# Bidirectional SSD layer, bidirectional gated linear attention layer, final RMS norm

A Trainium2 kernel in Tile, and a series of changes to it. Each change is traced through the code, then its result is given.

The kernel holds 512 tokens of width 1024 in four residual tiles `h`, normalises and transposes them into `uh` and `ul`, and multiplies by streamed weights that `Weights` loads and splits into high and low parts, three TensorE matmuls per product. The first layer runs eight groups: `proj_group` projects and convolves group g while the generator `scan_group` works through group g-1 in 128-token chunks, both directions merged into one weight tile per chunk. The second layer runs four heads, builds both directions' attention blocks in `att_part`, and ends in `proj_out` with the final norm. ScalarE does the activations and nearly all copies, VectorE the elementwise work and scans, GpSimd the small norm arithmetic and some DMAs. Semaphores derived from the recorded accesses of each tile order the engines, and a tag's slot is rewritten only after every access to its earlier tile.

## The inputs

The reference program's inputs, by name, type and shape:

~~~text
x: float32 [1, 512, 1024]
ssd_norm: float32 [1, 1024]
ssd_w_in: float32 [1, 1024, 6208]
ssd_conv_w: float32 [1, 5, 4096]
ssd_conv_b: float32 [1, 4096]
ssd_dt_bias: float32 [1, 2, 32]
ssd_a_log: float32 [1, 2, 32]
ssd_d: float32 [1, 32]
ssd_gnorm: float32 [1, 2048]
ssd_w_out: float32 [1, 2048, 1024]
gla_norm: float32 [1, 1024]
gla_w_in: float32 [1, 1024, 5152]
gla_w_gate: float32 [1, 2, 16, 512]
gla_b_gate: float32 [1, 2, 512]
gla_onorm: float32 [1, 512]
gla_w_out: float32 [1, 2048, 1024]
hy_norm: float32 [0, 1024]
hy_w_in: float32 [0, 1024, 8192]
hy_conv_w: float32 [0, 3, 6144]
hy_conv_b: float32 [0, 6144]
hy_ffn_w_in: float32 [0, 33, 64]
hy_ffn_b_in: float32 [0, 64]
hy_ffn_w_hid: float32 [0, 2, 64, 64]
hy_ffn_b_hid: float32 [0, 2, 64]
hy_ffn_freq: float32 [0, 3, 64]
hy_ffn_w_out: float32 [0, 64, 8192]
hy_d: float32 [0, 2, 2048]
hy_w_out: float32 [0, 2048, 1024]
ml_norm: float32 [0, 1024]
ml_w_in: float32 [0, 1024, 6160]
ml_conv_w: float32 [0, 5, 2048]
ml_conv_b: float32 [0, 2048]
ml_w_q: float32 [0, 4, 512, 256]
ml_w_k: float32 [0, 4, 512, 256]
ml_w_v: float32 [0, 4, 512, 512]
ml_gate_b: float32 [0, 2, 2, 4]
ml_skip: float32 [0, 4, 512]
ml_onorm: float32 [0, 512]
ml_w_out: float32 [0, 2048, 1024]
final_norm: float32 [1024]
~~~

## The kernel

This version passes the check below.

~~~python
from contextlib import ExitStack
import numpy as np
import concourse.bacc as bacc
import concourse.bass as bass
import concourse.tile as tile
from concourse import bass_utils, mybir
from concourse.masks import make_identity
F32 = mybir.dt.float32
F32R = mybir.dt.float32r
U8 = mybir.dt.uint8
AF = mybir.ActivationFunctionType
ALU = mybir.AluOpType
P = 128
L = 512
NT = 4
D = 1024
KD = 8
DI = 2048
EPS = 1e-6
G = 8
X0 = 2048
B0 = 4096
C0 = 5120
DT0 = 6144
GH = 4
GQ0 = 0
GK0 = 512
GV0 = 1024
GZ0 = 3072
GL0 = 5120
RAW_BUFS = 3
SPL_BUFS = 3
LOOK_RAW = 2
LOOK_SPL = 2
class Weights:
    def __init__(self, nc, pool):
        self.nc, self.pool = nc, pool
        self.specs = []
        self.raw = {}
        self.spl = {}
        self.pos = 0
        self.n_raw = 0
        self.n_spl = 0
    def add(self, src, shape, scale=None, pad=None):
        self.specs.append((src, shape, scale, pad))
    def _load(self, i):
        src, (a, b), scale, pad = self.specs[i]
        raw = self.pool.tile([P, 1024], F32, tag="wraw", name=f"wraw{i}", bufs=RAW_BUFS)
        v = raw[:, : a * b].rearrange("p (a b) -> p a b", a=a)
        if pad is None:
            self.nc.sync.dma_start(v, src)
        else:
            self.nc.gpsimd.memset(raw[:, : a * b], 0.0)
            for dst0, s in zip(pad, src):
                self.nc.sync.dma_start(v[:, :, dst0 : dst0 + s.shape[-1]], s)
        self.raw[i] = v
    def _split(self, i):
        nc = self.nc
        _, (a, b), scale, _ = self.specs[i]
        raw = self.raw.pop(i)
        hi = self.pool.tile([P, 1024], F32R, tag="whi", name=f"whi{i}", bufs=SPL_BUFS)
        lo = self.pool.tile([P, 1024], F32R, tag="wlo", name=f"wlo{i}", bufs=SPL_BUFS)
        vh = hi[:, : a * b].rearrange("p (a b) -> p a b", a=a)
        vl = lo[:, : a * b].rearrange("p (a b) -> p a b", a=a)
        if scale is None:
            nc.scalar.copy(vh, raw)
            nc.vector.tensor_tensor(out=vl, in0=raw, in1=vh.bitcast(F32), op=ALU.subtract)
        else:
            for j in range(a):
                g = scale[:, j : j + 1]
                nc.scalar.mul(vh[:, j], raw[:, j], g)
                nc.vector.scalar_tensor_tensor(
                    out=vl[:, j], in0=raw[:, j], scalar=g, in1=vh[:, j].bitcast(F32), op0=ALU.mult, op1=ALU.subtract
                )
        self.spl[i] = (vh, vl)
    def load_ahead(self):
        while self.n_raw < len(self.specs) and self.n_raw <= self.pos + LOOK_RAW:
            self._load(self.n_raw)
            self.n_raw += 1
    def next(self):
        n = len(self.specs)
        while self.n_spl < n and self.n_spl <= self.pos + LOOK_SPL:
            while self.n_raw <= self.n_spl:
                self._load(self.n_raw)
                self.n_raw += 1
            self._split(self.n_spl)
            self.n_spl += 1
        self.load_ahead()
        i = self.pos
        self.pos += 1
        return self.spl.pop(i)
def build(tc, I, out, dbg=None):
    nc = tc.nc
    ctx = ExitStack()
    dbg = dbg or {}
    def dump(name, ap):
        if name in dbg:
            nc.sync.dma_start(dbg[name], ap)
    with ctx:
        cp = ctx.enter_context(tc.tile_pool(name="cp", bufs=1))
        dr = ctx.enter_context(tc.tile_pool(name="dr", bufs=1, space=bass.MemoryType.DRAM))
        ps = ctx.enter_context(tc.tile_pool(name="ps", bufs=1, space=bass.MemoryType.PSUM))
        W = Weights(nc, cp)
        setup = ExitStack()
        ip = setup.enter_context(tc.tile_pool(name="ip", bufs=1))
        def mmb(name):
            return ps.tile([P, 512], F32, tag="mm", name=name, bufs=4)
        def wkb(name):
            return ps.tile([P, 512], F32, tag="wk", name=name, bufs=3)
        def cbb(name):
            return ps.tile([P, 512], F32, tag="cb", name=name, bufs=1)
        def mm3(pt, a, b, first, last):
            nc.tensor.matmul(pt, lhsT=a[0], rhs=b[0], start=first, stop=False)
            nc.tensor.matmul(pt, lhsT=a[0], rhs=b[1], start=False, stop=False)
            nc.tensor.matmul(pt, lhsT=a[1], rhs=b[0], start=False, stop=last)
        def split(hi, lo, src):
            nc.scalar.copy(hi, src)
            nc.vector.tensor_tensor(out=lo, in0=src, in1=hi.bitcast(F32), op=ALU.subtract)
        w_in1, w_out1 = I["ssd_w_in"][0], I["ssd_w_out"][0]
        w_in2, w_out2 = I["gla_w_in"][0], I["gla_w_out"][0]
        h = [cp.tile([P, D], F32, name=f"h{t}") for t in range(NT)]
        nrow = ip.tile([1, D], F32, name="nrow")
        nc.scalar.dma_start(nrow, I["ssd_norm"])
        for t in range(NT):
            nc.sync.dma_start(h[t], I["x"][0, t * P : (t + 1) * P, :])
        nbc2 = cp.tile([P, D], F32, name="nbc2")
        dsk = cp.tile([P, 32], F32, name="dsk")
        stA = ip.tile([P, P], F32, name="stA")
        stB = ip.tile([94, P], F32, name="stB")
        nc.gpsimd.memset(stB, 0.0)
        def small_loads():
            cw = I["ssd_conv_w"][0].rearrange("j (a b) -> j a b", b=P)
            nc.sync.dma_start(stB[92:93, 0:64], I["ssd_dt_bias"].rearrange("o d h -> o (d h)"))
            nc.sync.dma_start(stB[93:94, 0:64], I["ssd_a_log"].rearrange("o d h -> o (d h)"))
            nc.sync.dma_start(stB[0:32], cw[4])
            nc.sync.dma_start(stB[32:64], I["ssd_conv_b"][0].rearrange("(a b) -> a b", b=P))
            nc.sync.dma_start(stB[64:80], I["ssd_gnorm"][0].rearrange("(a b) -> a b", b=P))
            nc.sync.dma_start(stB[80:84], I["gla_onorm"][0].rearrange("(a b) -> a b", b=P))
            nc.sync.dma_start(stB[84:92], I["gla_b_gate"][0].rearrange("d (a b) -> (d a) b", b=P))
            nc.sync.dma_start(stA, cw[0:4].rearrange("j a b -> (j a) b"))
        idn = cp.tile([P, P], F32, name="idn")
        make_identity(nc, idn)
        one = cp.tile([P, P], F32, name="one")
        nc.vector.memset(one, 1.0)
        nhalf = cp.tile([P, 1], F32, name="nhalf")
        nc.vector.memset(nhalf, -0.5)
        ge = cp.tile([P, P], F32, name="ge")
        nc.gpsimd.affine_select(
            out=ge, in_=one, pattern=[[1, P]], compare_op=ALU.is_ge, fill=0.0, base=0, channel_multiplier=-1
        )
        rmf = cp.tile([P, L], F32, name="rmf")
        nc.vector.memset(rmf, 1.0)
        rmb = cp.tile([P, L], F32, name="rmb")
        nc.vector.memset(rmb, 1.0)
        nc.vector.memset(rmf.rearrange("p (c l) -> p c l", l=P)[:, :, 0:1], 0.0)
        nc.vector.memset(rmb.rearrange("p (c l) -> p c l", l=P)[:, :, P - 1 : P], 0.0)
        colA = cp.tile([P, P], F32, name="colA")
        colB = cp.tile([P, 94], F32, name="colB")
        def columns():
            pt = wkb("ptc")
            nc.tensor.transpose(pt[:, 0:94], stB, idn[0:94, 0:94])
            nc.tensor.transpose(pt[:, P : 2 * P], stA, idn)
            nc.scalar.mul(colB[:, 0:64], pt[:, 0:64], 0.5)
            nc.scalar.copy(colB[:, 64:94], pt[:, 64:94])
            nc.scalar.mul(colA, pt[:, P : 2 * P], 0.5)
        gnT, onT, bgT = colB[:, 64:80], colB[:, 80:84], colB[:, 84:92]
        dtbias, alog = colB[0:64, 92:93], colB[0:64, 93:94]
        def cwt(j, a):
            return colA[:, j * 32 + a : j * 32 + a + 1] if j < 4 else colB[:, a : a + 1]
        def cbias(a):
            return colB[:, 32 + a : 33 + a]
        def chan(w, c0, n=P):
            W.add(w[:, c0 : c0 + n].rearrange("(k p) f -> p k f", p=P), (KD, n))
        def tokm(w, c0):
            for kk in range(4):
                W.add(w[kk * 256 : (kk + 1) * 256, c0 : c0 + 512].rearrange("(k p) f -> p k f", p=P), (2, 512))
        def outw(w, r0, scale):
            for hf in range(2):
                for kk in range(2):
                    W.add(
                        w[r0 + kk * 256 : r0 + (kk + 1) * 256, hf * 512 : (hf + 1) * 512].rearrange(
                            "(k p) f -> p k f", p=P
                        ),
                        (2, 512),
                        scale=scale[:, kk * 2 : kk * 2 + 2],
                    )
        for g in range(G):
            if g % 2 == 0:
                tokm(w_in1, (g // 2) * 512)
            if g == 0:
                chan(w_in1, DT0, 64)
            chan(w_in1, B0 + g * P)
            chan(w_in1, C0 + g * P)
            chan(w_in1, X0 + g * 256)
            chan(w_in1, X0 + g * 256 + P)
            if g in (3, 5):
                outw(w_out1, (g // 2 - 1) * 512, gnT[:, 2 * (g - 3) : 2 * (g - 3) + 4])
        outw(w_out1, 2 * 512, gnT[:, 8:12])
        outw(w_out1, 3 * 512, gnT[:, 12:16])
        tokm(w_in2, GV0)
        W.add(
            [w_in2[:, GL0 + 16 * d : GL0 + 16 * (d + 1)].rearrange("(k p) f -> p k f", p=P) for d in range(2)],
            (KD, 64),
            pad=(0, 32),
        )
        for hd in range(GH):
            chan(w_in2, GQ0 + hd * P)
            chan(w_in2, GK0 + hd * P)
            if hd:
                outw(w_out2, (hd - 1) * 512, onT)
            tokm(w_in2, GZ0 + hd * 512)
            if hd + 1 < GH:
                tokm(w_in2, GV0 + (hd + 1) * 512)
        outw(w_out2, 3 * 512, onT)
        uh = cp.tile([P, KD, L], F32R, name="uh")
        ul = cp.tile([P, KD, L], F32R, name="ul")
        def rms(dst, ss, mul, add):
            nc.gpsimd.tensor_scalar(out=dst, in0=ss, scalar1=mul, scalar2=add, op0=ALU.mult, op1=ALU.add)
            nc.gpsimd.tensor_tensor(out=dst, in0=dst, in1=nhalf, op=ALU.pow)
        def norm_T(t, nb, xn):
            sa, sb, sc, rs = (cp.tile([P, 1], F32, tag=f"n{i}", name=f"n{i}", bufs=2) for i in range(4))
            hv = [h[t][:, i * 512 : (i + 1) * 512] for i in range(2)]
            xv = [xn[:, i * 512 : (i + 1) * 512] for i in range(2)]
            nc.scalar.activation(xv[0], hv[0], AF.Square, accum_out=sa)
            nc.gpsimd.tensor_scalar(out=sc, in0=sa, scalar1=1.0 / D, scalar2=EPS, op0=ALU.mult, op1=ALU.add)
            nc.scalar.activation(xv[1], hv[1], AF.Square, accum_out=sb)
            nc.gpsimd.tensor_scalar(out=rs, in0=sb, scalar1=1.0 / D, scalar2=sc, op0=ALU.mult, op1=ALU.add)
            nc.gpsimd.tensor_tensor(out=rs, in0=rs, in1=nhalf, op=ALU.pow)
            for hf in range(2):
                nc.vector.scalar_tensor_tensor(
                    out=xv[hf], in0=hv[hf], scalar=rs, in1=nb[hf], op0=ALU.mult, op1=ALU.mult
                )
                pt = wkb("ptn")
                for k in range(4):
                    nc.tensor.transpose(pt[:, k * P : (k + 1) * P], xv[hf][:, k * P : (k + 1) * P], idn)
                v = pt.rearrange("p (k l) -> p k l", k=4)
                sl = (slice(None), slice(hf * 4, hf * 4 + 4), slice(t * P, (t + 1) * P))
                split(uh[sl], ul[sl], v)
        def proj_ch(m=P):
            wh, wl = W.next()
            pt = mmb("pch")
            for k in range(KD):
                mm3(pt[0:m], (wh[:, k], wl[:, k]), (uh[:, k], ul[:, k]), k == 0, k == KD - 1)
            return pt
        def proj_tok(step=lambda: None):
            pts = [mmb(f"ptk{t}") for t in range(NT)]
            for kk in range(4):
                if kk:
                    step()
                wh, wl = W.next()
                for t in range(NT):
                    sl = slice(t * P, (t + 1) * P)
                    for j in range(2):
                        k = 2 * kk + j
                        mm3(pts[t], (uh[:, k, sl], ul[:, k, sl]), (wh[:, j], wl[:, j]), k == 0, k == KD - 1)
            return pts
        def proj_out(yts, step=lambda: None, done=lambda t, hf: None):
            for hf in range(2):
                pts = [mmb(f"po{t}") for t in range(NT)]
                for kk in range(2):
                    if hf or kk:
                        step()
                    wh, wl = W.next()
                    for t in range(NT):
                        for j in range(2):
                            k = 2 * kk + j
                            mm3(pts[t], yts(k, t), (wh[:, j], wl[:, j]), k == 0, k == 3)
                for t in range(NT):
                    hs = h[t][:, hf * 512 : (hf + 1) * 512]
                    nc.vector.tensor_tensor(out=hs, in0=hs, in1=pts[t], op=ALU.add)
                    done(t, hf)
        nbp = [mmb(f"nb{i}") for i in range(2)]
        for i in range(2):
            nc.tensor.matmul(
                nbp[i], lhsT=one[0:1], rhs=nrow[:, i * 512 : (i + 1) * 512], start=True, stop=True
            )
        W.load_ahead()
        for t in range(NT):
            norm_T(t, [b for b in nbp], ip.tile([P, D], F32, tag="xn", name=f"xn{t}", bufs=2))
        small_loads()
        nc.gpsimd.dma_start(dsk, I["ssd_d"][0].partition_broadcast(P))
        nc.gpsimd.dma_start(nbc2, I["gla_norm"][0].partition_broadcast(P))
        columns()
        dump("uh", uh.bitcast(F32))
        setup.close()
        with tc.tile_pool(name="sp", bufs=1, reuse_waits="tile") as sp:
            TM = {}
            def dt_part():
                pt = proj_ch(64)[0:64]
                def tl(n):
                    return sp.tile([64, L], F32, tag=n, name="d" + n, bufs=4 if n == "xw" else 2)
                v, e, s, q, r = (tl(n) for n in ("th", "et", "wt", "t2", "xw"))
                nc.scalar.activation(v, pt, AF.Identity, bias=dtbias)
                nc.scalar.activation(e, v, AF.Abs)
                nc.scalar.activation(e, e, AF.Exp, scale=-1.0)
                nc.vector.tensor_scalar(out=s, in0=e, scalar1=2.0, scalar2=None, op0=ALU.add)
                nc.vector.reciprocal(s, s)
                nc.vector.tensor_tensor(out=s, in0=s, in1=e, op=ALU.mult)
                nc.vector.tensor_tensor(out=q, in0=s, in1=s, op=ALU.mult)
                nc.vector.tensor_scalar(
                    out=r, in0=q, scalar1=2.0 / 13, scalar2=2.0 / 11, op0=ALU.mult, op1=ALU.add
                )
                nc.vector.tensor_tensor(out=r, in0=r, in1=q, op=ALU.mult)
                for c in (9, 7, 5, 3):
                    nc.vector.scalar_tensor_tensor(
                        out=r, in0=r, scalar=2.0 / c, in1=q, op0=ALU.add, op1=ALU.mult
                    )
                nc.vector.scalar_tensor_tensor(out=r, in0=r, scalar=2.0, in1=s, op0=ALU.add, op1=ALU.mult)
                nc.vector.scalar_tensor_tensor(out=v, in0=v, scalar=0.0, in1=r, op0=ALU.max, op1=ALU.add)
                ea = sp.tile([64, 1], F32, name="ea")
                nc.scalar.activation(ea, alog, AF.Exp)
                la = e
                nc.vector.tensor_scalar(out=la, in0=v, scalar1=ea, scalar2=-1.0, op0=ALU.mult, op1=ALU.mult)
                cum = q
                nc.vector.tensor_tensor_scan(
                    out=cum[0:32], data0=rmf[0:32], data1=la[0:32], initial=0.0, op0=ALU.mult, op1=ALU.add
                )
                nc.vector.tensor_tensor_scan(
                    out=cum[32:64, ::-1], data0=rmb[32:64, ::-1], data1=la[32:64, ::-1], initial=0.0,
                    op0=ALU.mult, op1=ALU.add,
                )
                cumd = dr.tile([G, 4, 8, P], F32, name="cumd")
                for cc in range(4):
                    for d in range(2):
                        nc.gpsimd.dma_start(
                            cumd[:, cc, 4 * d : 4 * d + 4], cum[32 * d : 32 * d + 32, cc * P : (cc + 1) * P]
                        )
                TM["cumd"] = cumd
                pt = wkb("ptd")
                pv = pt.rearrange("p (c k r) -> p c k r", c=4, k=2)
                for c in range(4):
                    nc.tensor.transpose(pv[:, c, 0], v[:, c * P : (c + 1) * P], idn[0:64, 0:64])
                    nc.tensor.transpose(pv[:, c, 1], cum[:, c * P : (c + 1) * P], idn[0:64, 0:64])
                dc = sp.tile([P, 4, 2, 64], F32, name="dc")
                nc.scalar.copy(dc, pv)
                dump("dt", v)
                dump("cum", cum)
                tot = sp.tile([64, 4], F32, name="tot")
                nc.vector.tensor_copy(tot[0:32], cum[0:32].rearrange("p (c l) -> p c l", l=P)[:, :, P - 1])
                nc.vector.tensor_copy(tot[32:64], cum[32:64].rearrange("p (c l) -> p c l", l=P)[:, :, 0])
                rr = sp.tile([64, 4, 64], F32, tag="y", name="rr", bufs=3)
                nc.vector.tensor_tensor(
                    out=rr,
                    in0=idn[0:64, 0:64].unsqueeze(1).to_broadcast([64, 4, 64]),
                    in1=tot.unsqueeze(2).to_broadcast([64, 4, 64]),
                    op=ALU.mult,
                )
                pt = wkb("ptt")
                nc.tensor.matmul(pt[:, 0:256], lhsT=one[0:64], rhs=rr.rearrange("p a b -> p (a b)"), start=True, stop=True)
                totb = sp.tile([P, 4, 64], F32, tag="y", name="totb", bufs=3)
                nc.scalar.copy(totb, pt[:, 0:256].rearrange("p (a b) -> p a b", a=4))
                dt, cu = dc[:, :, 0], dc[:, :, 1]
                diff = sp.tile([P, 4, 32], F32, name="diff")
                nc.vector.tensor_tensor(out=diff, in0=cu[:, :, 32:64], in1=cu[:, :, 0:32], op=ALU.subtract)
                ncb = sp.tile([P, 4, 32], F32, name="ncb")
                nc.vector.tensor_scalar(out=ncb, in0=cu[:, :, 32:64], scalar1=-1.0, scalar2=None, op0=ALU.mult)
                dlt = sp.tile([P, 4, 32], F32, name="dlt")
                nc.vector.tensor_tensor(out=dlt, in0=dt[:, :, 0:32], in1=dt[:, :, 32:64], op=ALU.subtract)
                ex = sp.tile([P, 4, 64], F32, name="ex")
                nc.scalar.activation(ex, cu, AF.Exp)
                ww = sp.tile([P, 4, 64], F32, name="ww")
                nc.vector.tensor_tensor(out=ww, in0=totb, in1=cu, op=ALU.subtract)
                nc.scalar.activation(ww, ww, AF.Exp)
                nc.vector.tensor_tensor(out=ww, in0=ww, in1=dt, op=ALU.mult)
                dec = sp.tile([P, 3, 2, 32], F32, name="dec")
                for j in (1, 2):
                    nc.scalar.activation(dec[:, j, 0], totb[:, j, 0:32], AF.Exp)
                    nc.scalar.activation(dec[:, j, 1], totb[:, 3 - j, 32:64], AF.Exp)
                TM.update(dt=dt, diff=diff, ncb=ncb, dlt=dlt, ex=ex, ww=ww, dec=dec)
            def conv_silu(pt, a, tag):
                cv = sp.tile([P, L], F32, tag=tag, name=f"cv{a}", bufs=2)
                th = sp.tile([P, L], F32, tag="th", name=f"th{a}", bufs=2)
                nc.scalar.activation(cv, pt, AF.Identity, bias=cbias(a), scale=cwt(2, a))
                for j in (1, 3, 0, 4):
                    s = j - 2
                    o0, o1 = max(0, -s), L - max(0, s)
                    nc.vector.scalar_tensor_tensor(
                        out=cv[:, o0:o1], in0=pt[:, o0 + s : o1 + s], scalar=cwt(j, a), in1=cv[:, o0:o1],
                        op0=ALU.mult, op1=ALU.add,
                    )
                nc.scalar.activation(th, cv, AF.Tanh)
                nc.vector.scalar_tensor_tensor(out=cv, in0=th, scalar=1.0, in1=cv, op0=ALU.add, op1=ALU.mult)
                return cv
            def proj_group(g, step):
                b = conv_silu(proj_ch(), 16 + g, "bch")
                step()
                c = conv_silu(proj_ch(), 24 + g, "cch")
                step()
                x0 = conv_silu(proj_ch(), 2 * g, "xch")
                step()
                x1 = conv_silu(proj_ch(), 2 * g + 1, "xch")
                dump(f"b{g}", b)
                dump(f"x{g}", x0)
                return b, c, x0, x1
            def z_gate(pts, pool, n):
                zs = []
                for t in range(NT):
                    z = pool.tile([P, 512], F32, tag="zs", name=f"zs{t}", bufs=n)
                    nc.scalar.activation(z, pts[t], AF.Tanh, scale=0.5)
                    nc.vector.scalar_tensor_tensor(
                        out=z, in0=z, scalar=1.0, in1=pts[t], op0=ALU.add, op1=ALU.mult
                    )
                    zs.append(z)
                return zs
            yT = {}
            def scan_group(g, bcx, zs):
                b, c, x0, x1 = bcx
                hs = slice(4 * g, 4 * g + 4)
                ex, ww, dec = TM["ex"], TM["ww"], TM["dec"]
                csl = [slice(cc * P, (cc + 1) * P) for cc in range(4)]
                def flat(t, d):
                    return t[:, d].rearrange("p a b -> p (a b)")
                bcs = {}
                def load_bc(cc):
                    bct = sp.tile([P, 2, 4, P], F32, tag="bct", name="bct", bufs=2)
                    nc.gpsimd.dma_start(
                        bct.rearrange("p d r l -> p (d r l)"),
                        TM["cumd"][g, cc].rearrange("a l -> (a l)").partition_broadcast(P),
                    )
                    bcs[cc] = bct
                load_bc(0)
                load_bc(1)
                xt = sp.tile([P, 4, 256], F32, tag="xt", name=f"xt{g}", bufs=2)
                for half in range(2):
                    pt = wkb("ptx")
                    for q in range(2):
                        for f, xx in enumerate((x0, x1)):
                            cc = half * 2 + q
                            nc.tensor.transpose(pt[:, q * 256 + f * P : q * 256 + (f + 1) * P], xx[:, csl[cc]], idn)
                    nc.scalar.copy(xt[:, 2 * half : 2 * half + 2], pt.rearrange("p (a b) -> p a b", a=2))
                bt = sp.tile([P, 4, P], F32, tag="bt", name=f"bt{g}", bufs=2)
                pt = wkb("ptb")
                for cc in range(4):
                    nc.tensor.transpose(pt[:, csl[cc]], b[:, csl[cc]], idn)
                nc.scalar.copy(bt, pt.rearrange("p (a b) -> p a b", a=4))
                cb = cbb("cb")
                for cc in range(4):
                    nc.tensor.matmul(cb[:, csl[cc]], lhsT=b[:, csl[cc]], rhs=c[:, csl[cc]], start=True, stop=True)
                yield
                dg = sp.tile([P, 4], F32, tag="dg", name="dg", bufs=2)
                jk = sp.tile([P, P], F32, tag="jk", name="jk", bufs=2)
                for cc in range(4):
                    nc.vector.scalar_tensor_tensor(
                        out=jk, in0=cb[:, csl[cc]], scalar=1.0, in1=idn, op0=ALU.mult, op1=ALU.mult,
                        accum_out=dg[:, cc : cc + 1],
                    )
                coef = sp.tile([P, 4, 4], F32, tag="coef", name="coef", bufs=2)
                nc.vector.tensor_tensor(
                    out=coef, in0=TM["dt"][:, :, 32 + 4 * g : 36 + 4 * g],
                    in1=dg.unsqueeze(2).to_broadcast([P, 4, 4]), op=ALU.mult,
                )
                nc.vector.tensor_tensor(
                    out=coef, in0=coef, in1=dsk[:, hs].unsqueeze(1).to_broadcast([P, 4, 4]), op=ALU.add
                )
                yh = sp.tile([P, 2, L], F32R, tag="yh", name=f"yh{g}", bufs=3)
                yl = sp.tile([P, 2, L], F32R, tag="yl", name=f"yl{g}", bufs=3)
                yT[g] = (yh, yl)
                ms, ys, S, xw = {}, {}, [], {}
                def wx(cc):
                    t = sp.tile([P, 2, 4, 64], F32, tag="xw", name=f"xw{cc}", bufs=4)
                    lo, hi = (0 if cc < 3 else 1), (2 if cc > 0 else 1)
                    wv = ww[:, cc].rearrange("p (d r) -> p d r", d=2)[:, lo:hi, hs]
                    n = hi - lo
                    nc.vector.tensor_tensor(
                        out=t[:, lo:hi],
                        in0=xt[:, cc].rearrange("p (r q) -> p r q", r=4).unsqueeze(1).to_broadcast([P, n, 4, 64]),
                        in1=wv.unsqueeze(3).to_broadcast([P, n, 4, 64]),
                        op=ALU.mult,
                    )
                    xw[cc] = t
                def states():
                    for j in range(3):
                        if j < 2:
                            wx(j)
                            wx(3 - j)
                        pt = wkb("pts")
                        nc.tensor.matmul(pt[:, 0:256], lhsT=bt[:, j], rhs=flat(xw[j], 0), start=True, stop=True)
                        nc.tensor.matmul(
                            pt[:, 256:512], lhsT=bt[:, 3 - j], rhs=flat(xw[3 - j], 1), start=True, stop=True
                        )
                        s = sp.tile([P, 2, 4, 64], F32, tag="st", name=f"st{j}", bufs=4)
                        pv = pt.rearrange("p (d r q) -> p d r q", d=2, r=4)
                        if j == 0:
                            nc.scalar.copy(s, pv)
                        else:
                            nc.vector.tensor_tensor(
                                out=s, in0=S[-1], in1=dec[:, j, :, hs].unsqueeze(3).to_broadcast([P, 2, 4, 64]),
                                op=ALU.mult,
                            )
                            nc.vector.tensor_tensor(out=s, in0=s, in1=pv, op=ALU.add)
                        S.append(s)
                def weights(cc):
                    bct = bcs.pop(cc)
                    et = sp.tile([P, 4, P], F32, tag="et", name="et", bufs=2)
                    wt = sp.tile([P, 4, P], F32, tag="wt", name="wt", bufs=2)
                    for r in range(4):
                        hh = 4 * g + r
                        nc.vector.scalar_tensor_tensor(
                            out=et[:, r], in0=bct[:, 0, r], scalar=TM["diff"][:, cc, hh : hh + 1], in1=bct[:, 1, r],
                            op0=ALU.add, op1=ALU.min,
                        )
                        nc.scalar.activation(et[:, r], et[:, r], AF.Exp, bias=TM["ncb"][:, cc, hh : hh + 1])
                        nc.scalar.activation(
                            wt[:, r], ge, AF.Identity, scale=TM["dlt"][:, cc, hh : hh + 1],
                            bias=TM["dt"][:, cc, 32 + hh : 33 + hh],
                        )
                    nc.vector.tensor_tensor(out=et, in0=et, in1=wt, op=ALU.mult)
                    nc.vector.tensor_tensor(
                        out=et, in0=et, in1=cb[:, csl[cc]].unsqueeze(1).to_broadcast([P, 4, P]), op=ALU.mult
                    )
                    ms[cc] = et
                    if cc < 2:
                        load_bc(cc + 2)
                def outputs(cc):
                    sl, et = csl[cc], ms.pop(cc)
                    pi = wkb("pti")
                    lo, hi = (0 if cc > 0 else 1), (2 if cc < 3 else 1)
                    if lo == 0:
                        nc.tensor.matmul(pi[:, 0:256], lhsT=c[:, sl], rhs=flat(S[cc - 1], 0), start=True, stop=True)
                    if hi == 2:
                        nc.tensor.matmul(pi[:, 256:512], lhsT=c[:, sl], rhs=flat(S[2 - cc], 1), start=True, stop=True)
                    n = hi - lo
                    t2 = sp.tile([P, 2, 4, 64], F32, tag="t2", name="t2", bufs=2)
                    ev = ex[:, cc].rearrange("p (d r) -> p d r", d=2)[:, lo:hi, hs]
                    nc.vector.tensor_tensor(
                        out=t2[:, lo:hi],
                        in0=pi.rearrange("p (d r q) -> p d r q", d=2, r=4)[:, lo:hi],
                        in1=ev.unsqueeze(3).to_broadcast([P, n, 4, 64]),
                        op=ALU.mult,
                    )
                    xc = sp.tile([P, 256], F32, tag="xc", name="xc", bufs=2)
                    for r in range(4):
                        q = slice(r * 64, (r + 1) * 64)
                        nc.scalar.mul(xc[:, q], xt[:, cc, q], coef[:, cc, r : r + 1])
                    py = wkb("pyi")
                    for r in range(4):
                        nc.tensor.matmul(
                            py[:, r * 64 : (r + 1) * 64], lhsT=et[:, r], rhs=xt[:, cc, r * 64 : (r + 1) * 64],
                            start=True, stop=True,
                        )
                    y = sp.tile([P, 256], F32, tag="y", name="y", bufs=3)
                    for i, d in enumerate(range(lo, hi)):
                        nc.vector.tensor_tensor(out=y, in0=xc if i == 0 else y, in1=flat(t2, d), op=ALU.add)
                    nc.vector.tensor_tensor(out=y, in0=y, in1=py[:, 0:256], op=ALU.add)
                    gz = zs[cc][:, (g % 2) * 256 : (g % 2 + 1) * 256]
                    nc.vector.tensor_tensor(out=y, in0=y, in1=gz, op=ALU.mult)
                    ss = sp.tile([P, 1], F32, tag="ss", name="ss", bufs=3)
                    rs = sp.tile([P, 1], F32, tag="rs", name="rs", bufs=3)
                    nc.scalar.activation(xc, y, AF.Square, scale=1.0 / 16, accum_out=ss)
                    rms(rs, ss, 1.0, 4 * EPS)
                    nc.scalar.mul(y, y, rs)
                    ys[cc] = y
                def transposed(half):
                    pt = wkb("pty")
                    for q in range(2):
                        y = ys.pop(2 * half + q)
                        for f in range(2):
                            nc.tensor.transpose(
                                pt[:, (f * 2 + q) * P : (f * 2 + q + 1) * P], y[:, f * P : (f + 1) * P], idn
                            )
                    ls = slice(half * 256, (half + 1) * 256)
                    split(yh[:, :, ls], yl[:, :, ls], pt.rearrange("p (f l) -> p f l", f=2))
                weights(0)
                yield
                states()
                yield
                weights(1)
                yield
                outputs(0)
                yield
                weights(2)
                yield
                outputs(1)
                yield
                weights(3)
                yield
                transposed(0)
                outputs(2)
                yield
                outputs(3)
                yield
                transposed(1)
            def yts1(pr):
                def f(k, t):
                    yh, yl = yT[2 * pr + k // 2]
                    sl = slice(t * P, (t + 1) * P)
                    return yh[:, k % 2, sl], yl[:, k % 2, sl]
                return f
            zs = {}
            grp = {}
            for g in range(G + 1):
                it = iter(scan_group(g - 1, grp.pop(g - 1), zs[(g - 1) // 2])) if g else iter(())
                left = [10, 4 * ((g % 2 == 0 and g < G) + (g < G) + (g in (3, 5, 8)))]
                def step():
                    n = -(-left[0] // max(left[1], 1))
                    left[0] -= n
                    left[1] -= 1
                    for _ in range(n):
                        next(it, None)
                if g < G:
                    if g % 2 == 0:
                        zs[g // 2] = z_gate(proj_tok(step), sp, 6)
                        step()
                    if g == 0:
                        dt_part()
                    grp[g] = proj_group(g, step)
                    step()
                if g in (3, 5, 8):
                    proj_out(yts1(g // 2 - 1 if g < 8 else 2), step)
                for _ in it:
                    pass
            proj_out(yts1(3))
        for t in range(NT):
            dump(f"h1_{t}", h[t])
        with tc.tile_pool(name="gp", bufs=1, reuse_waits="tile") as gp:
            nb2 = gp.tile([P, 4, D], F32, tag="big", name="nb2")
            n2 = [nbc2[:, i * 512 : (i + 1) * 512] for i in range(2)]
            wg = gp.tile([64, 512], F32, tag="gy", name="wg", bufs=2)
            for d in range(2):
                nc.gpsimd.dma_start(wg[32 * d : 32 * d + 16], I["gla_w_gate"][0, d])
            mk3 = gp.tile([P, P], F32, name="mk3")
            nc.vector.tensor_tensor(out=mk3, in0=one, in1=idn, op=ALU.add)
            lef = gp.tile([P, P], F32, tag="xx0", name="lef")
            nc.vector.tensor_tensor(out=lef, in0=mk3, in1=ge, op=ALU.subtract)
            mle = gp.tile([P, P], U8, name="mle")
            nc.vector.tensor_scalar(out=mle, in0=lef, scalar1=0.5, scalar2=None, op0=ALU.is_gt)
            for t in range(NT):
                norm_T(t, n2, nb2[:, t])
            def v_part(pts):
                vs = []
                for t in range(NT):
                    vh = gp.tile([P, 512], F32R, tag="vh", name="vh", bufs=5)
                    vl = gp.tile([P, 512], F32R, tag="vl", name="vl", bufs=5)
                    split(vh, vl, pts[t])
                    vs.append((vh, vl))
                return vs
            lgc = gp.tile([P, 8, L], F32, tag="big", name="lgc")
            def gates():
                pt = proj_ch(64)
                gl = gp.tile([64, L], F32, tag="bds", name="gl")
                nc.scalar.copy(gl, pt[0:64])
                ab = []
                for i in range(8):
                    d, hd = i // 4, i % 4
                    pt = wkb("ptg")
                    nc.tensor.matmul(
                        pt, lhsT=wg[32 * d : 32 * d + 16, hd * P : (hd + 1) * P], rhs=gl[32 * d : 32 * d + 16],
                        start=True, stop=True,
                    )
                    a = gp.tile([P, L], F32, tag=f"sc{i}", name=f"ab{i}")
                    nc.scalar.activation(a, pt, AF.Abs, bias=bgT[:, i : i + 1])
                    nc.vector.tensor_scalar(
                        out=lgc[:, i], in0=pt, scalar1=bgT[:, i : i + 1], scalar2=0.0, op0=ALU.add, op1=ALU.min
                    )
                    nc.scalar.activation(a, a, AF.Exp, scale=-1.0)
                    ab.append(a)
                for i in range(8):
                    nc.scalar.activation(ab[i], ab[i], AF.Ln, bias=1.0)
                for i in range(8):
                    a = ab[i]
                    nc.vector.tensor_tensor(out=a, in0=lgc[:, i], in1=a, op=ALU.subtract)
                    if i < 4:
                        nc.vector.tensor_tensor_scan(
                            out=lgc[:, i], data0=rmf, data1=a, initial=0.0, op0=ALU.mult, op1=ALU.add
                        )
                    else:
                        nc.vector.tensor_tensor_scan(
                            out=lgc[:, i, ::-1], data0=rmb[:, ::-1], data1=a[:, ::-1], initial=0.0,
                            op0=ALU.mult, op1=ALU.add,
                        )
            def b4(t):
                return t.rearrange("p (c l) -> p c l", l=P)
            def qk_part(hd):
                q = gp.tile([P, L], F32, tag="q", name=f"q{hd}", bufs=1)
                k = gp.tile([P, L], F32, tag="k", name=f"k{hd}", bufs=1)
                nc.scalar.mul(q, proj_ch(), float(P) ** -0.5)
                nc.scalar.copy(k, proj_ch())
                return q, k
            def att_part(hd, q, k):
                res = []
                q4, k4 = b4(q), b4(k)
                for d in range(2):
                    cu = b4(lgc[:, d * 4 + hd])
                    im, it = ((63, P - 1), (64, 0))[d]
                    qb, kb = (slice(1, 4), slice(0, 3)) if d == 0 else (slice(0, 3), slice(1, 4))
                    cm = gp.tile([P, 4, P], F32, tag="cm", name="cm", bufs=1)
                    ee = gp.tile([P, 4, P], F32, tag="ee", name="ee", bufs=2)
                    sc = [gp.tile([P, 4, P], F32, tag=f"sc{d * 4 + i}", name=f"sc{d * 4 + i}") for i in range(4)]
                    xx = gp.tile([P, 2, P], F32, tag=f"xx{d}", name="xx")
                    qm, km, qt, kt = sc
                    s16 = 1.0 / 16
                    eT = gp.tile([P, 4], F32, tag=f"eT{d}", name="eT", bufs=2)
                    nc.scalar.activation(eT, cu[:, :, it], AF.Exp, scale=s16)
                    nc.vector.tensor_tensor(
                        out=cm, in0=cu, in1=cu[:, :, im : im + 1].to_broadcast([P, 4, P]), op=ALU.subtract
                    )
                    nc.scalar.activation(ee, cm, AF.Exp, scale=s16)
                    nc.vector.tensor_tensor(out=qm, in0=ee, in1=q4, op=ALU.mult)
                    nc.scalar.activation(ee, cm, AF.Exp, scale=-s16)
                    nc.vector.tensor_tensor(out=km, in0=ee, in1=k4, op=ALU.mult)
                    e3 = gp.tile([P, 4, P], F32, tag="ee", name="e3", bufs=2)
                    nc.scalar.activation(e3[:, qb], cu[:, qb], AF.Exp, scale=s16)
                    if d == 0:
                        nc.vector.tensor_tensor(out=qt[:, 0:2], in0=e3[:, 1:3], in1=q4[:, 1:3], op=ALU.mult)
                        nc.vector.tensor_tensor(out=qt[:, 3], in0=e3[:, 3], in1=q4[:, 3], op=ALU.mult)
                        nc.scalar.mul(qt[:, 2], qt[:, 3], eT[:, 2:3])
                        nc.scalar.mul(xx, qt[:, 1:3], eT[:, 1:2])
                    else:
                        nc.vector.tensor_tensor(out=qt[:, 0], in0=e3[:, 0], in1=q4[:, 0], op=ALU.mult)
                        nc.vector.tensor_tensor(out=qt[:, 2:4], in0=e3[:, 1:3], in1=q4[:, 1:3], op=ALU.mult)
                        nc.scalar.mul(qt[:, 1], qt[:, 0], eT[:, 1:2])
                        nc.scalar.mul(xx, qt[:, 1:3], eT[:, 2:3])
                    nc.vector.tensor_tensor(
                        out=cm[:, kb], in0=cu[:, kb, it : it + 1].to_broadcast([P, 3, P]), in1=cu[:, kb], op=ALU.subtract
                    )
                    nc.scalar.activation(cm[:, kb], cm[:, kb], AF.Exp, scale=s16)
                    nc.vector.tensor_tensor(out=kt[:, kb], in0=cm[:, kb], in1=k4[:, kb], op=ALU.mult)
                    res.append((qm, km, qt, kt, xx))
                (qmf, kmf, qtf, ktf, xf), (qmb, kmb, qtb, ktb, xb) = res
                def fl(t):
                    return t.rearrange("p a b -> p (a b)")
                bd = cbb("bd")
                for J in range(4):
                    nc.tensor.matmul(bd[:, J * P : (J + 1) * P], lhsT=kmb[:, J], rhs=qmb[:, J], start=True, stop=True)
                bds = gp.tile([P, 4, P], F32, tag="bds", name="bds")
                nc.vector.tensor_tensor(
                    out=bds, in0=b4(bd), in1=mk3.unsqueeze(1).to_broadcast([P, 4, P]), op=ALU.mult
                )
                att = []
                for J in range(4):
                    pt = wkb("pta")
                    nc.tensor.matmul(pt[:, J * P : (J + 1) * P], lhsT=kmf[:, J], rhs=qmf[:, J], start=True, stop=True)
                    mm = lambda a, bb, l, r: nc.tensor.matmul(
                        pt[:, a * P : bb * P], lhsT=l, rhs=r, start=True, stop=True
                    )
                    if J == 0:
                        mm(1, 2, ktf[:, 0], qtf[:, 0])
                        mm(2, 4, ktf[:, 0], fl(xf))
                    elif J == 1:
                        mm(0, 1, ktb[:, 1], qtb[:, 0])
                        mm(2, 4, ktf[:, 1], fl(qtf[:, 1:3]))
                    elif J == 2:
                        mm(0, 2, ktb[:, 2], fl(qtb[:, 1:3]))
                        mm(3, 4, ktf[:, 2], qtf[:, 3])
                    else:
                        mm(0, 2, ktb[:, 3], fl(xb))
                        mm(2, 3, ktb[:, 3], qtb[:, 3])
                    nc.vector.copy_predicated(out=pt[:, J * P : (J + 1) * P], mask=mle, data=bds[:, J])
                    ah = gp.tile([P, L], F32R, tag="ah", name="ah", bufs=4)
                    al = gp.tile([P, L], F32R, tag="al", name="al", bufs=4)
                    split(ah, al, pt)
                    att.append((ah, al))
                return att
            yg = {}
            def o_part(hd, att, vs, zs):
                yh = gp.tile([P, 4, L], F32R, tag="gyh", name=f"gyh{hd}")
                yl = gp.tile([P, 4, L], F32R, tag="gyl", name=f"gyl{hd}")
                yg[hd] = (yh, yl)
                ys = {}
                def trans(t):
                    y = ys.pop(t)
                    sl = slice(t * P, (t + 1) * P)
                    pt = wkb("ptyg")
                    for f in range(4):
                        nc.tensor.transpose(pt[:, f * P : (f + 1) * P], y[:, f * P : (f + 1) * P], idn)
                    split(yh[:, :, sl], yl[:, :, sl], b4(pt))
                for t in range(NT):
                    sl = slice(t * P, (t + 1) * P)
                    po = wkb("pto")
                    for J in range(4):
                        ah, al = att[J]
                        mm3(po, (ah[:, sl], al[:, sl]), vs[J], J == 0, J == 3)
                    y = gp.tile([P, 512], F32, tag="gy", name="gy", bufs=2)
                    ss = gp.tile([P, 1], F32, tag="ss", name="ss", bufs=3)
                    rs = gp.tile([P, 1], F32, tag="rs", name="rs", bufs=3)
                    nc.scalar.activation(y, po, AF.Square, accum_out=ss)
                    rms(rs, ss, 1.0 / 128, 4 * EPS)
                    nc.vector.scalar_tensor_tensor(out=y, in0=po, scalar=rs, in1=zs[t], op0=ALU.mult, op1=ALU.mult)
                    ys[t] = y
                    if t:
                        trans(t - 1)
                trans(NT - 1)
            def yts2(hd):
                def f(k, t):
                    yh, yl = yg[hd]
                    sl = slice(t * P, (t + 1) * P)
                    return yh[:, k, sl], yl[:, k, sl]
                return f
            vs = v_part(proj_tok())
            gates()
            for hd in range(GH):
                q, k = qk_part(hd)
                att = att_part(hd, q, k)
                if hd:
                    proj_out(yts2(hd - 1))
                zs = z_gate(proj_tok(), gp, 5)
                o_part(hd, att, vs, zs)
                if hd + 1 < GH:
                    vs = v_part(proj_tok())
            nb3 = gp.tile([P, 4, D], F32, tag="big", name="nb3")
            nc.gpsimd.dma_start(nb3[:, 0], I["final_norm"].partition_broadcast(P))
            part = {}
            def final(t, hf):
                hs = h[t][:, hf * 512 : (hf + 1) * 512]
                nb = nb3[:, 0, hf * 512 : (hf + 1) * 512]
                ss = gp.tile([P, 1], F32, tag="ss", name="ss", bufs=3)
                if hf == 0:
                    o = gp.tile([P, 512], F32, tag=f"sc{t}", name=f"o{t}")
                    se = gp.tile([P, 1], F32, tag=f"se{t}", name=f"se{t}")
                    nc.scalar.activation(o, hs, AF.Square, accum_out=ss)
                    nc.gpsimd.tensor_scalar(out=se, in0=ss, scalar1=1.0 / D, scalar2=EPS, op0=ALU.mult, op1=ALU.add)
                    nc.vector.tensor_tensor(out=o, in0=hs, in1=nb, op=ALU.mult)
                    part[t] = (o, se)
                    return
                o, se = part[t]
                o2 = gp.tile([P, 512], F32, tag=f"sc{4 + t}", name=f"o2{t}")
                rs = gp.tile([P, 1], F32, tag="rs", name="rs", bufs=3)
                nc.scalar.activation(o2, hs, AF.Square, accum_out=ss)
                nc.gpsimd.tensor_scalar(out=rs, in0=ss, scalar1=1.0 / D, scalar2=se, op0=ALU.mult, op1=ALU.add)
                nc.gpsimd.tensor_tensor(out=rs, in0=rs, in1=nhalf, op=ALU.pow)
                nc.vector.scalar_tensor_tensor(out=o2, in0=hs, scalar=rs, in1=nb, op0=ALU.mult, op1=ALU.mult)
                nc.sync.dma_start(out[0, t * P : (t + 1) * P, 512:1024], o2)
                nc.scalar.mul(o, o, rs)
                nc.scalar.dma_start(out[0, t * P : (t + 1) * P, 0:512], o)
            proj_out(yts2(GH - 1), done=final)
NAMES = (
    "x", "ssd_norm", "ssd_w_in", "ssd_conv_w", "ssd_conv_b", "ssd_dt_bias", "ssd_a_log", "ssd_d", "ssd_gnorm",
    "ssd_w_out", "gla_norm", "gla_w_in", "gla_w_gate", "gla_b_gate", "gla_onorm", "gla_w_out", "final_norm",
)
def kernel(**inputs):
    arrs = {n: np.ascontiguousarray(np.asarray(inputs[n])) for n in NAMES}
    nc = bacc.Bacc("TRN2", target_bir_lowering=False, num_devices=1)
    aps = {
        n: nc.dram_tensor(f"in_{n}_dram", a.shape, mybir.dt.from_np(a.dtype), kind="ExternalInput").ap()
        for n, a in arrs.items()
    }
    o = nc.dram_tensor("out_dram", (1, L, D), F32, kind="ExternalOutput").ap()
    with tile.TileContext(nc) as tc:
        build(tc, aps, o)
    res = bass_utils.run_bass_kernel_spmd(nc, [{f"in_{n}_dram": a for n, a in arrs.items()}], core_ids=[0])
    return np.asarray(res.results[0]["out_dram"])
~~~

## The check

Each version is built for the chip and then run in the instruction-level simulator with its race detector on. The run must end, and the outputs must be finite and agree with the reference within bounds. A version can fail by a data race (a PSUM bank conflict among them), a semaphore race, a deadlock, NaN or inf, wrong values, a read of memory that it has not written, or a refusal by the build. The simulator fills memory that was never written with NaN and refuses most reads of bytes that still belong to an earlier tile. Tile gives a tile its slot at its first write; tiles of one tag take their slots in the order in which the code first writes them, while other ready work may be reordered; a deadlock over slots is found when the kernel is built.

## Change 1, to the kernel above

~~~diff
--- before.py
+++ after.py
@@ -148,6 +148,8 @@
         nc.gpsimd.affine_select(
             out=ge, in_=one, pattern=[[1, P]], compare_op=ALU.is_ge, fill=0.0, base=0, channel_multiplier=-1
         )
+        mlt = cp.tile([P, P], U8, name="mlt")
+        nc.vector.tensor_scalar(out=mlt, in0=ge, scalar1=0.5, scalar2=None, op0=ALU.is_lt)
         rmf = cp.tile([P, L], F32, name="rmf")
         nc.vector.memset(rmf, 1.0)
         rmb = cp.tile([P, L], F32, name="rmb")
@@ -288,8 +290,8 @@
             def dt_part():
                 pt = proj_ch(64)[0:64]
                 def tl(n):
-                    return sp.tile([64, L], F32, tag=n, name="d" + n, bufs=4 if n == "xw" else 2)
-                v, e, s, q, r = (tl(n) for n in ("th", "et", "wt", "t2", "xw"))
+                    return sp.tile([64, L], F32, tag=n, name="d" + n, bufs=4 if n in ("xw", "st") else 2)
+                v, e, s, q, r = (tl(n) for n in ("th", "st", "xch", "t2", "xw"))
                 nc.scalar.activation(v, pt, AF.Identity, bias=dtbias)
                 nc.scalar.activation(e, v, AF.Abs)
                 nc.scalar.activation(e, e, AF.Exp, scale=-1.0)
@@ -350,12 +352,10 @@
                 totb = sp.tile([P, 4, 64], F32, tag="y", name="totb", bufs=3)
                 nc.scalar.copy(totb, pt[:, 0:256].rearrange("p (a b) -> p a b", a=4))
                 dt, cu = dc[:, :, 0], dc[:, :, 1]
-                diff = sp.tile([P, 4, 32], F32, name="diff")
-                nc.vector.tensor_tensor(out=diff, in0=cu[:, :, 32:64], in1=cu[:, :, 0:32], op=ALU.subtract)
-                ncb = sp.tile([P, 4, 32], F32, name="ncb")
-                nc.vector.tensor_scalar(out=ncb, in0=cu[:, :, 32:64], scalar1=-1.0, scalar2=None, op0=ALU.mult)
-                dlt = sp.tile([P, 4, 32], F32, name="dlt")
-                nc.vector.tensor_tensor(out=dlt, in0=dt[:, :, 0:32], in1=dt[:, :, 32:64], op=ALU.subtract)
+                eb = sp.tile([P, 4, 64], F32, name="eb")
+                nc.vector.tensor_scalar(out=eb, in0=dt, scalar1=1e-38, scalar2=None, op0=ALU.max)
+                nc.scalar.activation(eb, eb, AF.Ln)
+                nc.vector.tensor_tensor(out=eb, in0=eb, in1=cu, op=ALU.subtract)
                 ex = sp.tile([P, 4, 64], F32, name="ex")
                 nc.scalar.activation(ex, cu, AF.Exp)
                 ww = sp.tile([P, 4, 64], F32, name="ww")
@@ -366,7 +366,7 @@
                 for j in (1, 2):
                     nc.scalar.activation(dec[:, j, 0], totb[:, j, 0:32], AF.Exp)
                     nc.scalar.activation(dec[:, j, 1], totb[:, 3 - j, 32:64], AF.Exp)
-                TM.update(dt=dt, diff=diff, ncb=ncb, dlt=dlt, ex=ex, ww=ww, dec=dec)
+                TM.update(dt=dt, eb=eb, ex=ex, ww=ww, dec=dec)
             def conv_silu(pt, a, tag):
                 cv = sp.tile([P, L], F32, tag=tag, name=f"cv{a}", bufs=2)
                 th = sp.tile([P, L], F32, tag="th", name=f"th{a}", bufs=2)
@@ -412,7 +412,7 @@
                     return t[:, d].rearrange("p a b -> p (a b)")
                 bcs = {}
                 def load_bc(cc):
-                    bct = sp.tile([P, 2, 4, P], F32, tag="bct", name="bct", bufs=2)
+                    bct = sp.tile([P, 2, 4, P], F32, tag="bct", name="bct", bufs=4)
                     nc.gpsimd.dma_start(
                         bct.rearrange("p d r l -> p (d r l)"),
                         TM["cumd"][g, cc].rearrange("a l -> (a l)").partition_broadcast(P),
@@ -491,20 +491,16 @@
                         S.append(s)
                 def weights(cc):
                     bct = bcs.pop(cc)
-                    et = sp.tile([P, 4, P], F32, tag="et", name="et", bufs=2)
-                    wt = sp.tile([P, 4, P], F32, tag="wt", name="wt", bufs=2)
-                    for r in range(4):
-                        hh = 4 * g + r
-                        nc.vector.scalar_tensor_tensor(
-                            out=et[:, r], in0=bct[:, 0, r], scalar=TM["diff"][:, cc, hh : hh + 1], in1=bct[:, 1, r],
-                            op0=ALU.add, op1=ALU.min,
-                        )
-                        nc.scalar.activation(et[:, r], et[:, r], AF.Exp, bias=TM["ncb"][:, cc, hh : hh + 1])
-                        nc.scalar.activation(
-                            wt[:, r], ge, AF.Identity, scale=TM["dlt"][:, cc, hh : hh + 1],
-                            bias=TM["dt"][:, cc, 32 + hh : 33 + hh],
-                        )
-                    nc.vector.tensor_tensor(out=et, in0=et, in1=wt, op=ALU.mult)
+                    for d in range(2):
+                        for r in range(4):
+                            i = d * 32 + 4 * g + r
+                            nc.scalar.activation(
+                                bct[:, d, r], bct[:, d, r], AF.Exp, bias=TM["eb"][:, cc, i : i + 1]
+                            )
+                    et = bct[:, 0]
+                    nc.vector.copy_predicated(
+                        out=et, mask=mlt.unsqueeze(1).to_broadcast([P, 4, P]), data=bct[:, 1]
+                    )
                     nc.vector.tensor_tensor(
                         out=et, in0=et, in1=cb[:, csl[cc]].unsqueeze(1).to_broadcast([P, 4, P]), op=ALU.mult
                     )
@@ -618,7 +614,7 @@
             wg = gp.tile([64, 512], F32, tag="gy", name="wg", bufs=2)
             for d in range(2):
                 nc.gpsimd.dma_start(wg[32 * d : 32 * d + 16], I["gla_w_gate"][0, d])
-            mk3 = gp.tile([P, P], F32, name="mk3")
+            mk3 = one
             nc.vector.tensor_tensor(out=mk3, in0=one, in1=idn, op=ALU.add)
             lef = gp.tile([P, P], F32, tag="xx0", name="lef")
             nc.vector.tensor_tensor(out=lef, in0=mk3, in1=ge, op=ALU.subtract)
~~~

The change builds each weight tile in place in `bct`, exponentiating both directions with bias `eb` before `copy_predicated` merges them by `mlt`, gives `bct` four slots, retags `dt_part` scratch and aliases `mk3` to `one`. Two things are to be checked: whether every entry whose `Exp` may overflow is kept out of `et`, and whether the pools fit in SBUF with four `bct` slots.

`mlt` is 1 where `ge` is below 0.5, that is at column l < partition p. `bct[:, d, r]` holds direction d's `cum` at l, and `eb` is ln dt minus `cum` at p. The forward difference of sums is positive only for l < p, and `copy_predicated` overwrites exactly those columns of `bct[:, 0]`. The backward one is positive only for l > p, which is not copied. `et` receives no overflowed entry.

Two more `bct` slots cost 8 KiB per partition and `eb` 1 KiB, while `et` and `wt` return 8 KiB and `diff`, `ncb`, `dlt` 1.5 KiB. `mlt` adds 128 bytes to `cp`, and `gp` loses 512 with `mk3`. The pools fit.

Each `Exp` runs before the merge, over all 128 columns, d = 0 first. At l = 0, p = 127 its exponent is 127 steps of dt·exp(a_log), plus ln dt. Softplus of 0 is 0.69, so `a_log` = 0 already gives 88, and fp32 exp overflows near 88.7. No line bounds the exponent now that `op1=ALU.min` is gone, so a slightly larger dt or `a_log` makes `Exp` write inf into `bct`. The merge would discard it on a chip, but the check fails on inf.

Verdict: it produces NaN or inf.

Result: the version produced NaN or inf.

~~~text
NonfiniteError: dt.float32@bct_1582_set+384:[[1024, 128], [1, 128]]_acted has 987 nonfinite elements, 6.024169921875%
~~~

## Change 2, to the kernel above

~~~diff
--- before.py
+++ after.py
@@ -148,6 +148,8 @@
         nc.gpsimd.affine_select(
             out=ge, in_=one, pattern=[[1, P]], compare_op=ALU.is_ge, fill=0.0, base=0, channel_multiplier=-1
         )
+        mlt = cp.tile([P, P], U8, name="mlt")
+        nc.vector.tensor_scalar(out=mlt, in0=ge, scalar1=0.5, scalar2=None, op0=ALU.is_lt)
         rmf = cp.tile([P, L], F32, name="rmf")
         nc.vector.memset(rmf, 1.0)
         rmb = cp.tile([P, L], F32, name="rmb")
@@ -288,8 +290,8 @@
             def dt_part():
                 pt = proj_ch(64)[0:64]
                 def tl(n):
-                    return sp.tile([64, L], F32, tag=n, name="d" + n, bufs=4 if n == "xw" else 2)
-                v, e, s, q, r = (tl(n) for n in ("th", "et", "wt", "t2", "xw"))
+                    return sp.tile([64, L], F32, tag=n, name="d" + n, bufs=4 if n in ("xw", "st") else 2)
+                v, e, s, q, r = (tl(n) for n in ("th", "st", "xch", "t2", "xw"))
                 nc.scalar.activation(v, pt, AF.Identity, bias=dtbias)
                 nc.scalar.activation(e, v, AF.Abs)
                 nc.scalar.activation(e, e, AF.Exp, scale=-1.0)
@@ -350,12 +352,10 @@
                 totb = sp.tile([P, 4, 64], F32, tag="y", name="totb", bufs=3)
                 nc.scalar.copy(totb, pt[:, 0:256].rearrange("p (a b) -> p a b", a=4))
                 dt, cu = dc[:, :, 0], dc[:, :, 1]
-                diff = sp.tile([P, 4, 32], F32, name="diff")
-                nc.vector.tensor_tensor(out=diff, in0=cu[:, :, 32:64], in1=cu[:, :, 0:32], op=ALU.subtract)
-                ncb = sp.tile([P, 4, 32], F32, name="ncb")
-                nc.vector.tensor_scalar(out=ncb, in0=cu[:, :, 32:64], scalar1=-1.0, scalar2=None, op0=ALU.mult)
-                dlt = sp.tile([P, 4, 32], F32, name="dlt")
-                nc.vector.tensor_tensor(out=dlt, in0=dt[:, :, 0:32], in1=dt[:, :, 32:64], op=ALU.subtract)
+                eb = sp.tile([P, 4, 64], F32, name="eb")
+                nc.vector.tensor_scalar(out=eb, in0=dt, scalar1=1e-38, scalar2=None, op0=ALU.max)
+                nc.scalar.activation(eb, eb, AF.Ln)
+                nc.vector.tensor_tensor(out=eb, in0=eb, in1=cu, op=ALU.subtract)
                 ex = sp.tile([P, 4, 64], F32, name="ex")
                 nc.scalar.activation(ex, cu, AF.Exp)
                 ww = sp.tile([P, 4, 64], F32, name="ww")
@@ -366,7 +366,7 @@
                 for j in (1, 2):
                     nc.scalar.activation(dec[:, j, 0], totb[:, j, 0:32], AF.Exp)
                     nc.scalar.activation(dec[:, j, 1], totb[:, 3 - j, 32:64], AF.Exp)
-                TM.update(dt=dt, diff=diff, ncb=ncb, dlt=dlt, ex=ex, ww=ww, dec=dec)
+                TM.update(dt=dt, eb=eb, ex=ex, ww=ww, dec=dec)
             def conv_silu(pt, a, tag):
                 cv = sp.tile([P, L], F32, tag=tag, name=f"cv{a}", bufs=2)
                 th = sp.tile([P, L], F32, tag="th", name=f"th{a}", bufs=2)
@@ -491,20 +491,17 @@
                         S.append(s)
                 def weights(cc):
                     bct = bcs.pop(cc)
-                    et = sp.tile([P, 4, P], F32, tag="et", name="et", bufs=2)
-                    wt = sp.tile([P, 4, P], F32, tag="wt", name="wt", bufs=2)
-                    for r in range(4):
-                        hh = 4 * g + r
-                        nc.vector.scalar_tensor_tensor(
-                            out=et[:, r], in0=bct[:, 0, r], scalar=TM["diff"][:, cc, hh : hh + 1], in1=bct[:, 1, r],
-                            op0=ALU.add, op1=ALU.min,
-                        )
-                        nc.scalar.activation(et[:, r], et[:, r], AF.Exp, bias=TM["ncb"][:, cc, hh : hh + 1])
-                        nc.scalar.activation(
-                            wt[:, r], ge, AF.Identity, scale=TM["dlt"][:, cc, hh : hh + 1],
-                            bias=TM["dt"][:, cc, 32 + hh : 33 + hh],
-                        )
-                    nc.vector.tensor_tensor(out=et, in0=et, in1=wt, op=ALU.mult)
+                    for d in range(2):
+                        for r in range(4):
+                            i = d * 32 + 4 * g + r
+                            nc.scalar.activation(
+                                bct[:, d, r], bct[:, d, r], AF.Identity, bias=TM["eb"][:, cc, i : i + 1]
+                            )
+                    et = bct[:, 0]
+                    nc.vector.copy_predicated(
+                        out=et, mask=mlt.unsqueeze(1).to_broadcast([P, 4, P]), data=bct[:, 1]
+                    )
+                    nc.scalar.activation(et, et, AF.Exp)
                     nc.vector.tensor_tensor(
                         out=et, in0=et, in1=cb[:, csl[cc]].unsqueeze(1).to_broadcast([P, 4, P]), op=ALU.mult
                     )
@@ -618,7 +615,7 @@
             wg = gp.tile([64, 512], F32, tag="gy", name="wg", bufs=2)
             for d in range(2):
                 nc.gpsimd.dma_start(wg[32 * d : 32 * d + 16], I["gla_w_gate"][0, d])
-            mk3 = gp.tile([P, P], F32, name="mk3")
+            mk3 = one
             nc.vector.tensor_tensor(out=mk3, in0=one, in1=idn, op=ALU.add)
             lef = gp.tile([P, P], F32, tag="xx0", name="lef")
             nc.vector.tensor_tensor(out=lef, in0=mk3, in1=ge, op=ALU.subtract)
~~~

The change builds each weight tile in place in `bct`, adding `eb`, merging directions with `copy_predicated` under `mlt`, then applying one `Exp`; it also retags `dt_part` scratch and aliases `mk3` to `one`. Two things are to be checked: whether the two `bct` slots can be released by `outputs` for the loads that `weights` issues earlier, and whether the merge leaves only entries of the valid direction in `et`.

`et = bct[:, 0]` is a view, so chunk cc's slot stays in use until the four `py` matmuls of `outputs(cc)` have read `et[:, r]`. `weights(0)` ends with `load_bc(2)` and `weights(1)` with `load_bc(3)`, both before `outputs(0)` in the code. The `py` matmuls of `outputs(0)` and `outputs(1)` need `et` from the first two loads, `xt` and a `wk` bank. `weights` takes no `wk` tile, and none of these inputs comes from chunk 2 or 3. The first two outputs therefore free the two slots while the loads wait, and other ready work may pass them. No circle forms.

`cumd` is stored as 4·d + r, matching `bct[:, d, r]`, and i = d·32 + 4g + r picks the same row of `eb`. After `Identity` each entry is `cum` at column l minus `cum` at partition p, plus ln dt. `mlt` is 1 only for l < p, so those columns take the backward row and l >= p keeps the forward row. Both differences are at most zero there, so the single `Exp` gives at most dt. The backward diagonal is still added through `coef`. In `dt_part` the last reads of `s` and `e` need no later tile of `xch` or `st`, so those slots are released, and every read of `one` as all ones stands before the sum that now overwrites it.

Verdict: it passes the check.

Result: the version passed the check.

## Change 3, on top of change 2

~~~diff
--- before.py
+++ after.py
@@ -412,7 +412,7 @@
                     return t[:, d].rearrange("p a b -> p (a b)")
                 bcs = {}
                 def load_bc(cc):
-                    bct = sp.tile([P, 2, 4, P], F32, tag="bct", name="bct", bufs=2)
+                    bct = sp.tile([P, 2, 4, P], F32, tag="bct", name="bct", bufs=4)
                     nc.gpsimd.dma_start(
                         bct.rearrange("p d r l -> p (d r l)"),
                         TM["cumd"][g, cc].rearrange("a l -> (a l)").partition_broadcast(P),
~~~

The change raises the number of slots of tag `bct` in `load_bc` from two to four. Two things are to be checked: whether the `sp` pool, together with `cp`, fits in SBUF with two more `bct` tiles, and whether each `bct` slot is rewritten by a later `load_bc` only after `outputs` has read the `et` held in it.

A `bct` tile is [P, 2, 4, P] in fp32, 4 KiB per partition, so two more slots add 8 KiB to `sp`. Relative to the kernel at the top, the version it starts from gave up tags `et` and `wt`, two 2 KiB slots each, and `diff`, `ncb` and `dlt` at 512 bytes each. That is 9.5 KiB, against 1 KiB for `eb` in `sp` and 128 bytes for `mlt` in `cp`. After the 8 KiB, `sp` is still 512 bytes smaller than in the kernel at the top, more than `mlt` takes. `gp` has no `bct`. The pools fit.

Each group issues four loads into four slots, so `load_bc(0)` of group g+1 needs a slot that a chunk of group g or an earlier one has released. `et` is a view of `bct`, so the slot's accesses include the `Identity` calls, `copy_predicated`, `Exp`, the product with `cb` and the four matmuls with `lhsT=et[:, r]`. The new DMA waits for all of them. Those matmuls need nothing from group g+1, so every slot is released and none is overwritten early.

Verdict: it passes the check.

Result: the version passed the check.

## Change 4, to the kernel above

~~~diff
--- before.py
+++ after.py
@@ -288,8 +288,8 @@
             def dt_part():
                 pt = proj_ch(64)[0:64]
                 def tl(n):
-                    return sp.tile([64, L], F32, tag=n, name="d" + n, bufs=4 if n == "xw" else 2)
-                v, e, s, q, r = (tl(n) for n in ("th", "et", "wt", "t2", "xw"))
+                    return sp.tile([64, L], F32, tag=n, name="d" + n, bufs=4 if n in ("xw", "st") else 2)
+                v, e, s, q, r = (tl(n) for n in ("th", "st", "xch", "t2", "xw"))
                 nc.scalar.activation(v, pt, AF.Identity, bias=dtbias)
                 nc.scalar.activation(e, v, AF.Abs)
                 nc.scalar.activation(e, e, AF.Exp, scale=-1.0)
~~~

The change moves the `dt_part` scratch tiles `e` and `s` from tags `et` and `wt` to tags `st` and `xch`, with four slots for `st`. Two things are to be checked: whether `s` gives up its `xch` slot before `conv_silu` needs it for `x1`, and whether `e`, also read as `la`, gives up its `st` slot before `states` needs it.

Tag `xch` has two slots, and in code order its first tiles are `s`, then `x0` and `x1` of group 0, because `dt_part()` stands before `proj_group(g, step)`. So, while `s` is held, `x0` takes the free slot and `x1` has to wait for the one of `s`. The last read of `s` is `in1=s` in the `scalar_tensor_tensor` with `scalar=2.0`. It depends on `v`, `e`, `s`, `q` and `r`, which come from `proj_ch(64)` and `dtbias`, never from a convolution. That read completes without `x1`, and the first write of `x1` waits for it.

Tag `st` has four slots in both places. `e` is the first tile and the three `s` tiles of `states` in group 0 are the next three, so no state before group 1 has to wait for the slot of `e`. `la = e` is read last by the two `tensor_tensor_scan` calls, which read only `la`, `rmf` and `rmb` and write over `q`. They finish without any state, so the slot is released.

Tiles [64, 512], [P, 512] and [P, 2, 4, 64] all take 2 KiB per partition, so no tag grows. The later tiles write all 128 partitions themselves.

Verdict: it passes the check.

Result: the version passed the check.

## Change 5, to the kernel above

~~~diff
--- before.py
+++ after.py
@@ -618,7 +618,7 @@
             wg = gp.tile([64, 512], F32, tag="gy", name="wg", bufs=2)
             for d in range(2):
                 nc.gpsimd.dma_start(wg[32 * d : 32 * d + 16], I["gla_w_gate"][0, d])
-            mk3 = gp.tile([P, P], F32, name="mk3")
+            mk3 = one
             nc.vector.tensor_tensor(out=mk3, in0=one, in1=idn, op=ALU.add)
             lef = gp.tile([P, P], F32, tag="xx0", name="lef")
             nc.vector.tensor_tensor(out=lef, in0=mk3, in1=ge, op=ALU.subtract)
~~~

The change drops the separate `mk3` tile and makes `mk3` a name for `one`, so that the sum of `one` and `idn` is written over `one`. Two things are to be checked: whether every use of `one` as all ones is ordered before that write, and whether the elementwise add may write its output over its own input `in0`.

As all ones, `one` is read by `affine_select` for `ge`, by the two matmuls with `lhsT=one[0:1]`, and by the matmul with `lhsT=one[0:64]` in `dt_part`. All stand earlier in the code than the sum, which now writes the same tile. Its write is recorded against those reads, so VectorE waits for GpSimd and TensorE to finish them. After the sum only `lef` and the product into `bds` read the tile, both under the name `mk3`, and both want ones plus identity. No later line needs plain ones.

In the add, `out` and `in0` are the same [P, P] fp32 pattern, so each element is written at the address it was read from. The Trainium skill's page "VectorE: DVE Perf Modes" states that `tensor_tensor` has no two-port mode, which is the one that splits a tensor into halves, and fp32 runs one element per cycle. Each element is read before its own result lands, and no other element uses that address. The sum is the same as in a separate tile.

`gp` loses 512 bytes per partition and `cp` is unchanged, so the pools still fit.

Verdict: it passes the check.

Result: the version passed the check.
